# A change to a kernel

A Trainium2 kernel in raw Bass. Each change is traced through the code before it is run; then its result is given, and at the end why.

## The inputs

From the reference program:

~~~python
D_MODEL = 2048
BATCH = 1
SEQ = 512
DEPTH = 1
D_MIX = D_MODEL
D_LRU = D_MIX // 2
N_LRU_BLOCKS = 16
LRU_BLOCK = D_LRU // N_LRU_BLOCKS
CONV_WIDTH = 4
LRU_C = 8.0
D_ATT = D_MIX - D_LRU
ATT_HEAD_DIM = 128
N_ATT_HEADS = D_ATT // ATT_HEAD_DIM
Q_BLOCK = 128
D_FF = 4 * D_MODEL
N_MOD = 6
EPS = 1e-6
D_IN_PROJ = 2 * D_LRU + 3 * D_ATT + N_ATT_HEADS
kernel_name = "hymba_rglru_fox_sandwich_adaln"
_drawn_inputs = setup_inputs
def setup_inputs(seed: int = 0) -> dict:
    key = jax.random.key(seed)
    ks = jax.random.split(key, 24)
    L, D = DEPTH, D_MODEL
    nrm = jax.random.normal
    def gain(k, n):
        return 1.0 + 0.05 * nrm(k, (L, n), jnp.float32)
    a0 = jax.random.uniform(ks[12], (L, D_LRU), jnp.float32, minval=0.9, maxval=0.999)
    return {
        "x": nrm(ks[0], (BATCH, SEQ, D), jnp.float32),
        "c": nrm(ks[1], (BATCH, D), jnp.float32),
        "w_ada": 0.5 * nrm(ks[2], (L, D, N_MOD * D), jnp.float32) * D ** -0.5,
        "b_ada": 0.01 * nrm(ks[3], (L, N_MOD * D), jnp.float32),
        "g_pre_mix": gain(ks[4], D),
        "g_post_mix": gain(ks[5], D),
        "g_pre_mlp": gain(ks[6], D),
        "g_post_mlp": gain(ks[7], D),
        "w_in": nrm(ks[8], (L, D, D_IN_PROJ), jnp.float32) * D ** -0.5,
        "conv_w": nrm(ks[9], (L, CONV_WIDTH, D_LRU), jnp.float32) * CONV_WIDTH ** -0.5,
        "conv_b": 0.01 * nrm(ks[10], (L, D_LRU), jnp.float32),
        "w_rg": nrm(ks[11], (L, N_LRU_BLOCKS, LRU_BLOCK, LRU_BLOCK), jnp.float32) * LRU_BLOCK ** -0.5,
        "b_rg": 0.01 * nrm(ks[13], (L, D_LRU), jnp.float32),
        "w_ig": nrm(ks[14], (L, N_LRU_BLOCKS, LRU_BLOCK, LRU_BLOCK), jnp.float32) * LRU_BLOCK ** -0.5,
        "b_ig": 0.01 * nrm(ks[15], (L, D_LRU), jnp.float32),
        "lru_lambda": jnp.log(a0) - jnp.log1p(-a0),
        "b_forget": jax.random.uniform(ks[16], (L, N_ATT_HEADS), jnp.float32, minval=1.0, maxval=4.0),
        "g_lru_out": gain(ks[17], D_LRU),
        "g_att_out": gain(ks[18], D_ATT),
        "w_out": nrm(ks[19], (L, D_MIX, D), jnp.float32) * D_MIX ** -0.5,
        "w_ff1": nrm(ks[20], (L, D, D_FF), jnp.float32) * D ** -0.5,
        "w_ff2": nrm(ks[21], (L, D_FF, D), jnp.float32) * D_FF ** -0.5,
    }
def setup_inputs(seed=0):
    import zlib
    import numpy as np
    out = dict(_drawn_inputs(seed))
    spreads = {}
    factors = {'b_ada': 3.546,
     'g_pre_mix': 3.179,
     'g_post_mix': 3.594,
     'g_pre_mlp': 3.634,
     'g_post_mlp': 3.89,
     'conv_b': 8.0,
     'b_rg': 57.955,
     'b_ig': 48.554,
     'g_lru_out': 5.506,
     'g_att_out': 5.555}
    for name, (base, spread) in spreads.items():
        noise = np.random.default_rng([zlib.crc32(name.encode()), seed]).standard_normal(out[name].shape)
        drawn = base * np.exp(spread * noise) if base else spread * noise
        out[name] = __import__('jax').numpy.asarray(drawn.astype(out[name].dtype))
    for name, factor in factors.items():
        out[name] = (out[name] * factor).astype(out[name].dtype)
    return out
~~~

## The kernel

This version passes the check below. Parts that the changes do not touch are left out, as marked.

~~~python
from contextlib import ExitStack
import concourse.bass as bass
from concourse import mybir
F32 = mybir.dt.float32
F32R = mybir.dt.float32r
ALU = mybir.AluOpType
ACT = mybir.ActivationFunctionType
AX = mybir.AxisListType.X
P = 128
EPS = 1e-6
LRU_C = 8.0
MASKED = -1e30
RING = 4
COLS = 512
LAG = 3
TAKE_LAG = 2
def hybrid_layer(nc, x, c, w_ada, b_ada, g_pre_mix, g_post_mix, g_pre_mlp, g_post_mlp, w_in, conv_w, conv_b,
                 w_rg, b_rg, w_ig, b_ig, lru_lambda, b_forget, g_lru_out, g_att_out, w_out, w_ff1, w_ff2, out):
    S, D = x.shape[1], x.shape[2]
# ... lines 20 to 29 left out
    FT = FF // P
    assert (S, D, DH, KT, NT, CT, FT, CW, HEADS, LB) == (512, 2048, 128, 16, 4, 8, 4, 4, 8, 64)
    x2 = x.rearrange("b s d -> (b s) d")
    out2 = out.rearrange("b s d -> (b s) d")
    w_ada2, w_in2, w_out2, w_ff12, w_ff22 = (w.rearrange("l k n -> (l k) n") for w in (w_ada, w_in, w_out, w_ff1, w_ff2))
    PASSES = [(4, 0, 2), (5, 2, 4), (None, 4, 8)]
    FIRST_UNITS, P_UNIT, Q_UNIT, BACK_UNIT = [], {}, {}, {}
    for which, (_, j0, j1) in enumerate(PASSES):
        for j in range(j0, j1):
            if which:
                BACK_UNIT[j] = len(FIRST_UNITS)
                FIRST_UNITS.append((which, j - j0))
            P_UNIT[j] = len(FIRST_UNITS)
            FIRST_UNITS.append((which, j))
            Q_UNIT[j] = len(FIRST_UNITS)
            FIRST_UNITS.append((None, j))
    assert len(BACK_UNIT) == 6
    DONE_PAIRS = {gi: j1 for gi, _, j1 in PASSES if gi is not None}
    V_FROM = [DONE_PAIRS.get(gi, 0) for gi in range(8)]
    START = [8 * gi - sum(V_FROM[:gi]) for gi in range(9)]
    U_LAST = len(FIRST_UNITS)
    U_PROJ = U_LAST + 2
    U_ATT = U_PROJ + START[8]
    U_OUT = U_ATT + HEADS
    U_MLP = U_OUT + 24
# ... lines 55 to 61 stand in the diff
        stream.append(("w", n))
        ada_of[n] = []
        for _ in range(ada_after(n)):
            a = len(ada_pos)
            ada_of[n].append(a)
            ada_pos[a] = len(stream)
            stream.append(("ada", a))
    POS_MLP = len(stream)
    assert len(ada_pos) == 16 * 8
    HALVES = KT
    PRODUCTS = 14
    W_BEFORE = [1, 1, 1, 1, 1, 1, 1, 1, 1, 1, 2, 2, 2, 0]
    W_MADE = {1: 2, 3: 3, 5: 4, 7: 5, 9: 6, 10: 7, 11: 8, 13: 9}
    assert sum(W_BEFORE) == HALVES
    A11, S_1, S_2, S_4, S_3, A12, A22 = range(7)
    SUM_OF = {1: 1, 2: 2, 4: 3, 6: 4}
    READS_BEFORE = [0, 1, 2, 3, 4, 6, 7]
    LAST = CHUNKS - 1
    LAST_ORDER = (0, 3, 1, 2)
    LAST_COLS = (0, 2, 1, 3)
    SUMS_AT = {14: 0, 20: 1, 26: 2, 28: 3, 33: 4, 36: 5, 40: 6, 45: 7, 52: 8, 57: 9}
    SUMS_IN = {0: 3, 1: 7, 2: 2, 3: 3, 4: 6, 5: 7, 6: 1, 7: 3, 8: 5, 9: 7}
# ... lines 84 to 89 stand in the diff
        return pos % RING, 16 * (pos // RING + 1)
    def unit(n):
        return (*place(main_pos[n]), n % RING)
    def lo_count(n):
        return n + 1
    with ExitStack() as ctx:
        def sb(name, shape, dt=F32):
            return ctx.enter_context(nc.sbuf_tensor(name, shape, dt))
        def sem(name):
            return ctx.enter_context(nc.semaphore(name))
        def overlay(*specs):
            with ExitStack() as phase:
                return [phase.enter_context(nc.sbuf_tensor(n, s, d)) for n, s, d in specs]
        stat = sb("stat", [P, 96])
        raw = sb("raw", [P, RING, 2 * COLS])
        w_hi = sb("w_hi", [P, RING, 2 * COLS], F32R)
        w_lo = sb("w_lo", [P, RING, 2 * COLS], F32R)
        ident = sb("ident", [P, P])
        ones = sb("ones", [P, P])
        causal = sb("causal", [P, P])
        vrow = sb("vrow", [P, P])
        vcol = sb("vcol", [P, 112])
        acc = sb("acc", [P, 2, COLS])
        acc_init = sb("acc_init", [P, COLS])
        g_row = sb("g_row", [P, COLS])
        ssq = sb("ssq", [P, COLS])
        cc = sb("cc", [P, 4, KT])
        A1, S1, A2, S2 = (sb(n, [P, KT]) for n in ("A1", "S1", "A2", "S2"))
        lam = sb("lam", [P, 8, CT])
        wf_raw = sb("wf_raw", [P, KT, HEADS])
        bf = sb("bf", [HEADS, 1])
        eps = sb("eps", [P, 1])
        mod = sb("mod", [P, 4])
        sb("to_line", [P, 56])
        G_PRE_MIX, G_PRE_MLP, CONVW, CONVB, B_RG, B_IG, LAMBDA, G_LRU, G_ATT = 0, 16, 32, 64, 72, 80, 88, 96, 104
        h_hi, x_tok, gst0, xnT, gst1, junk = overlay(
            ("h_hi", [P, KT, COLS], F32R), ("x_tok", [P, NT, D], F32), ("gst0", [P, 8, 2, 256], F32),
            ("xnT", [P, KT, COLS], F32), ("gst1", [P, 8, 2, 256], F32), ("junk", [P, D], F32))
        _, h_lo, hs, rg, ig, ut, wrg, wig, a_sq, sq = overlay(
            ("pad2", [P, KT, COLS], F32), ("h_lo", [P, KT, COLS], F32R), ("hs", [P, CT, COLS], F32),
            ("rg", [P, CT, COLS], F32), ("ig", [P, CT, COLS], F32), ("ut", [P, CT, COLS], F32),
            ("wrg", [P, CT, P], F32), ("wig", [P, CT, P], F32), ("a_sq", [P, 2, COLS], F32), ("sq", [P, COLS], F32))
        yl_hi, yl_lo, ya_hi, ya_lo, yacc, qT, kT, vv, LP, PT, nF, nFm = overlay(
            ("yl_hi", [P, CT, COLS], F32R), ("yl_lo", [P, CT, COLS], F32R), ("ya_hi", [P, HEADS, COLS], F32R),
            ("ya_lo", [P, HEADS, COLS], F32R), ("yacc", [P, NT, 2, COLS], F32), ("qT", [P, HEADS, S], F32),
# ... lines 135 to 140 stand in the diff
            ("xr2", [P, D], F32), ("x1diag", [P, NT, P], F32), ("junk2", [P, COLS], F32), ("yq", [P, 2, COLS], F32),
            ("pad8", [P, 352], F32), ("w1_raw", [P, 2, 2 * COLS], F32))
        x1r, G2, junk3, gated = overlay(("x1r", [P, NT, D], F32), ("G2", [P, D], F32), ("junk3", [P, 2, COLS], F32),
                                        ("gated", [P, 2, 2, COLS], F32))
        junk_x1, = overlay(("junk_x1", [P, D], F32))
        _, op_hi, s_tmp, _, op_lo, u_raw = overlay(
            ("pad5", [P, 64 * 256], F32), ("op_hi", [P, 7, 2, 256], F32R), ("s_tmp", [P, 2, 256], F32),
            ("pad6", [P, 32 * 256], F32), ("op_lo", [P, 7, 2, 256], F32R), ("u_raw", [P, FT, COLS], F32))
        acc_odd = sq
# ... lines 150 to 155 stand in the diff
            return rows[:, t, :].rearrange("p (s r c) -> p s r c", s=2, r=2)[:, :, part, :]
        def rest(t, r):
            return y2[:, t, LAST_COLS[2 + r] * COLS:(LAST_COLS[2 + r] + 1) * COLS]
        def u_block(i):
            k0, t0 = {A11: (0, 0), S_3: (0, 0), A12: (2, 0), A22: (2, 256)}[i]
            return u_raw[:, k0:k0 + 2, t0:t0 + 256]
        with ExitStack() as whole:
            banks = [whole.enter_context(nc.psum_tensor(f"bank{b}", [P, COLS], F32)) for b in range(8)]
        pairs = [ctx.enter_context(nc.psum_tensor(f"pair{b}", [P, 2, COLS], F32)) for b in range(4)]
        SET_P, SET_Q = banks[:4], banks[4:]
        f_scr = nc.dram_tensor("f_scratch", [HEADS, S], F32, kind="Internal").ap()
        k_scr = nc.dram_tensor("k_scratch", [2 * 4, P, S], F32, kind="Internal").ap()
        x1_scr = nc.dram_tensor("x1_scratch", [S, D], F32, kind="Internal").ap()
        gate_scr = nc.dram_tensor("gate_scratch", [2, D], F32, kind="Internal").ap()
        raw_in = [sem(f"raw_in{i}") for i in range(RING)]
        hi_ready = sem("hi_ready")
        lo_ready = sem("lo_ready")
        unit_used = sem("unit_used")
        ada_used = sem("ada_used")
        vec_in, c_in, bf_in, wf_in, gw_in = (sem(n) for n in ("vec_in", "c_in", "bf_in", "wf_in", "gw_in"))
# ... lines 176 to 182 stand in the diff
        acc_read = sem("acc_read")
        mod_read = sem("mod_read")
        gain_in = sem("gain_in")
        gate_ready = sem("gate_ready")
        const_ready = sem("const_ready")
        vec_turned, vcol_ready = sem("vec_turned"), sem("vcol_ready")
        c_exp, dve_step, act_step, pool_step = (sem(n) for n in ("c_exp", "dve_step", "act_step", "pool_step"))
        lam_exp, kp_ready = sem("lam_exp"), sem("kp_ready")
        x_ssq, x_std, x_scaled, xt_done, xt_copied = (sem(n) for n in ("x_ssq", "x_std", "x_scaled", "xt_done", "xt_copied"))
        h_hi_ready, h_sum, h_lo_ready = (sem(n) for n in ("h_hi_ready", "h_sum", "h_lo_ready"))
        u_copied, conv_done, z_done, sig_done = (sem(n) for n in ("u_copied", "conv_done", "z_done", "sig_done"))
        decay_ready, m_ready, root_ready, ix_ready, bx_ready, scan_done, gelu_done, y_done, ssq_done = (
            sem(n) for n in ("decay_ready", "m_ready", "root_ready", "ix_ready", "bx_ready", "scan_done", "gelu_done",
                             "y_done", "ssq_done"))
        q_copied, k_copied, v_copied = sem("q_copied"), sem("k_copied"), sem("v_copied")
        wf_zero, wf_hi_ready, wf_lo_ready, f_done, f_read, f_exp = (
            sem(n) for n in ("wf_zero", "wf_hi_ready", "wf_lo_ready", "f_done", "f_read", "f_exp"))
        nf_ready, nf_stored, nfm_ready = sem("nf_ready"), sem("nf_stored"), sem("nfm_ready")
        nf_in = [sem(f"nf_in{i}") for i in range(2)]
        row_done, row_std, row_ready = sem("row_done"), sem("row_std"), sem("row_ready")
        yl_hi_ready, yl_lo_ready = sem("yl_hi_ready"), sem("yl_lo_ready")
        score_done, score_read, neg_max, exp_done, prob_ready, pt_done, pt_copied, pv_done = (
            sem(n) for n in ("score_done", "score_read", "neg_max", "exp_done", "prob_ready", "pt_done", "pt_copied", "pv_done"))
        ya_sq, ya_hi_ready, ya_lo_ready, att_ssq = (sem(n) for n in ("ya_sq", "ya_hi_ready", "ya_lo_ready", "att_ssq"))
        half_copied, y_sum, y_sq, y_gated = (sem(n) for n in ("half_copied", "y_sum", "y_sq", "y_gated"))
# ... lines 208 to 256 left out
        def _(sp):
# ... lines 258 to 268 left out
            def source(n):
                if n < U_LAST:
# ... lines 271 to 273 left out
                    gi = PASSES[which][0]
                    return rows(w_in2, pair * 2 * P, 0 if gi is None else D_LRU + gi * COLS)
                if n < U_PROJ:
                    return rows(w_in2, (n - U_LAST) * 8 * P, (CT - 1) * P, 8, P)
                if n < U_ATT:
                    g = max(gi for gi in range(8) if START[gi] <= n - U_PROJ)
                    v = n - U_PROJ - START[g] + V_FROM[g]
# ... lines 281 to 306 left out
            def load(pos):
                slot, _ = place(pos)
# ... lines 309 to 406 left out
        def _(pe):
# ... lines 408 to 411 left out
            def feature_major(bank_of, w, act_hi, act_lo, kt, n_kt, blocks=range(4), first=0, free=None):
                hi, lo = w
                for m in blocks:
                    for what in (free or {}).get(m, []):
                        pe.wait_ge(*what)
                    b, cols = bank_of[m], slice(m * P, (m + 1) * P)
                    pe.matmul(b[:, :], lo[:, cols], act_hi[:, kt, :], start=(kt == first), stop=False)
                    pe.matmul(b[:, :], hi[:, cols], act_lo[:, kt, :], start=False, stop=False)
                    last = pe.matmul(b[:, :], hi[:, cols], act_hi[:, kt, :], start=False, stop=(kt == n_kt - 1))
                return last
            def token_major(bank_of, w, act_hi, act_lo, kt, n_kt, tiles=range(NT), free=None):
                hi, lo = w
                for t in tiles:
                    for what in (free or {}).get(t, []):
                        pe.wait_ge(*what)
                    b, tok = bank_of[t], slice(t * P, (t + 1) * P)
                    pe.matmul(b[:, :], act_lo[:, kt, tok], hi, start=(kt == 0), stop=False)
                    pe.matmul(b[:, :], act_hi[:, kt, tok], lo, start=False, stop=False)
                    last = pe.matmul(b[:, :], act_hi[:, kt, tok], hi, start=False, stop=(kt == n_kt - 1))
                return last
            def sums_ready(m):
                if m < 8:
                    pe.wait_ge(sums_added, m + 1)
                else:
                    pe.wait_ge(ada_used, 8 * (m - 7))
# ... lines 437 to 443 stand in the diff
                        last = pe.transpose(bank[:, b * P:(b + 1) * P], block_, ident[:, :])
                last.then_inc(acc_read, 1)
# ... lines 446 to 452 stand in the diff
                for t in range(NT):
                    last = pe.matmul(bank[:, t:t + 1], ssq[:, t * P:(t + 1) * P], ones[:, 0:1], start=True, stop=True)
                last.then_inc(row_done, 1)
            pe.wait_ge(const_ready, 1)
            for t in range(NT):
                pe.wait_ge(x_scaled, t + 1)
                if t >= 2:
                    pe.wait_ge(xt_copied, 4 * (t - 1))
                for kt in range(KT):
                    last = pe.transpose(banks[4 * (t % 2) + kt // 4][:, kt % 4 * P:(kt % 4 + 1) * P],
                                        x_tok[:, t, kt * P:(kt + 1) * P], ident[:, :])
                    if kt % 4 == 3:
                        last.then_inc(xt_done, 1)
            pe.wait_ge(const_ready, 2)
            pe.wait_ge(vec_in, 16 * 9)
            pe.wait_ge(xt_copied, KT)
            pe.transpose(banks[7][:, 0:112], vrow[0:112, :], ident[0:112, 0:112]).then_inc(vec_turned, 1)
            pe.wait_ge(vcol_ready, 1)
            column_job(0, banks[7])
            def first_unit(n, k):
                which, pair = FIRST_UNITS[n]
                if k == 0:
                    unit_ready(n)
                    if which and pair == 0:
                        pe.wait_ge(spilled, 4 * which)
# ... lines 478 to 509 left out
            def scores(h):
# ... lines 511 to 517 left out
                for i in (1, 0, 2, 3):
                    n_keys = (i + 1) * P
                    b, c0 = SCORE_AT[i]
                    last = pe.matmul(b[:, c0:c0 + n_keys], qT[:, h, i * P:(i + 1) * P], kT[:, h, 0:n_keys], start=True, stop=True)
                    if i != 0:
                        last.then_inc(score_done, 1)
            GATES_AFTER = {U_PROJ: [0], U_PROJ + 1: [1], U_PROJ + 2: [2], U_PROJ + 3: [3], U_PROJ + 5: [4, 5], U_PROJ + 7: [6, 7]}
# ... lines 525 to 532 left out
            for gi in range(8):
                bank_of = (SET_P, SET_Q)[(gi + gi // 6) % 2]
                free = sums_taken(bank_of, START[gi])
                if gi == 0:
                    pe.wait_ge(u_copied, 4)
                elif gi == 1:
                    free = {m: [(sig_done, 13 + m)] for m in range(4)}
                elif gi in (2, 3):
                    pe.wait_ge(gelu_done, 4 * (gi - 1))
                elif gi in (4, 5):
                    pe.wait_ge(q_copied, 4 * (gi - 3))
                else:
                    if gi == 6:
# ... lines 546 to 554 left out
                for v in range(V_FROM[gi], 8):
                    n = U_PROJ + START[gi] + v - V_FROM[gi]
                    unit_ready(n)
                    for k in range(2):
                        w = w_tile(n % RING, k)
                        opens = free if 2 * v + k == 2 * V_FROM[gi] else None
                        if gi < 6:
                            last = feature_major(bank_of, w, h_hi, h_lo, 2 * v + k, KT, first=2 * V_FROM[gi], free=opens)
# ... lines 563 to 567 left out
                    if n - U_PROJ in SUMS_AT:
                        for s, count in {1: [(gelu_done, 4)], 2: [(gelu_done, 8)], 3: [(q_copied, 4)], 4: [(q_copied, 8)],
                                         5: [(k_copied, 4)], 6: [(k_copied, 8)], 7: [(v_copied, 4)]}[gi]:
                            pe.wait_ge(s, count)
                        cg = SUMS_AT[n - U_PROJ]
                        (column_job if cg in COLUMNS else row_job)(8 + cg, banks[SUMS_IN[cg]])
                    if gi == 6 and v == 6:
                        pe.wait_ge(ssq_done, CT)
                        stats_job(banks[2])
                    if gi == 7 and v == 5:
# ... lines 578 to 678 left out
            for t in range(NT):
                pe.wait_ge(x1diag_ready, t + 1)
                spread = pe.matmul(SET_Q[3][:, t * P:(t + 1) * P], ones[:, :], x1diag[:, t, :], start=True, stop=True)
            spread.then_inc(rstd_spread, 1)
            def w1_piece(ck, q, blocks=range(FT), relu_before={}):
# ... lines 684 to 688 left out
                for m in blocks:
                    if m in relu_before:
                        pe.wait_ge(relu_done, relu_before[m])
                    b, cols = pairs[m // 2][:, m % 2, :], slice(m * P, (m + 1) * P)
# ... lines 693 to 698 left out
            def product(ck, n, first=False):
# ... lines 700 to 709 left out
                bank = pairs[2 + (i + r) % 2]
                fresh = i in (0, 1, 5, 6)
                for k in range(2):
                    hi, lo = w_tile(n % 2, k)
                    for tt in range(2):
                        tok = slice(tt * P, (tt + 1) * P)
                        pe.matmul(bank[:, tt, :], op_lo[:, i, k, tok], hi, start=(fresh and k == 0), stop=False, skip_group_check=True)
                        pe.matmul(bank[:, tt, :], op_hi[:, i, k, tok], lo, start=False, stop=False, skip_group_check=True)
                        last = pe.matmul(bank[:, tt, :], op_hi[:, i, k, tok], hi, start=False, stop=(k == 1), skip_group_check=True)
                last.then_inc(product_done, 1)
            def iteration(ck, first=False):
                q = 0
                for n in range(PRODUCTS):
                    for _ in range(W_BEFORE[n]):
# ... lines 724 to 766 left out
            def last_unit(e, t, bank):
                half = e % 2
                i, tok = ((A11, A12), (S_1, A22))[t // 2][half], slice(t % 2 * P, (t % 2 + 1) * P)
                for k in range(2):
                    hi, lo = w_tile((2, 3, 0, 1)[e % 4], k)
                    pe.matmul(bank, op_lo[:, i, k, tok], hi, start=(half == 0 and k == 0), stop=False)
                    pe.matmul(bank, op_hi[:, i, k, tok], lo, start=False, stop=False)
                    done = pe.matmul(bank, op_hi[:, i, k, tok], hi, start=False, stop=(half == 1 and k == 1))
# ... lines 775 to 794 left out
        def _(act):
# ... lines 796 to 800 left out
            def hi_part(n):
# ... lines 802 to 805 left out
                cells = slice(0, 2 * width(n))
# ... lines 807 to 839 left out
            def spill(which):
# ... lines 841 to 843 left out
                kept = slice(4 * which, 4 * which + 4)
                for m in range(4):
                    act.activation(xnT[:, 4 * which + m, :], banks[m][:, :], ACT.Copy).then_inc(spilled, 1)
                act.wait_ge(spilled, 4 * (which + 1))
                act.dma_start(k_scr[kept].rearrange("m p n -> p m n"), xnT[:, kept, :]).then_inc(spill_stored, 16)
# ... lines 849 to 862 left out
            def sigmoids(ch):
                act.wait_ge(z_done, ch + 1)
                act.wait_ge(spill_stored, 32)
# ... lines 866 to 879 left out
            def gelu(ch):
                act.wait_ge(unit_used, U_PROJ + (8 if ch < 4 else 16))
# ... lines 882 to 889 left out
            for n in range(U_LAST, U_ATT + LAG):
                hi_part(n)
                if n == U_ATT:
                    act.wait_ge(unit_used, U_ATT - 4)
                    for ch in range(CT):
                        act.activation(yl_hi[:, ch, :], hs[:, ch, :], ACT.Copy, scale=col(G_LRU, ch)).then_inc(yl_hi_ready, 1)
                    exps(0)
                done = n - LAG + 1
                if done == U_LAST:
                    act.wait_ge(unit_used, U_LAST)
                    for ch in range(CT - 1):
                        copy_u(ch)
                if done == U_PROJ:
                    act.wait_ge(unit_used, U_PROJ)
                    copy_u(CT - 1)
                e = n - U_PROJ
                for ch in {3: [0], 4: [1], 5: [2], 6: [3], 8: [4, 5], 10: [6, 7]}.get(e, []):
                    sigmoids(ch)
                for ch in {7: [0, 1, 2, 3], 11: [4, 5], 12: [6, 7]}.get(e, []):
                    decay(ch)
                if e == 13:
                    for ch in range(CT):
                        root(ch)
                if e == 14:
                    for ch in range(4):
                        gelu(ch)
# ... lines 916 to 922 stand in the diff
                for gi in (2, 3):
                    if done == U_PROJ + START[gi + 1]:
# ... lines 925 to 931 stand in the diff
                if e == START[6] + 3:
                    act.wait_ge(f_done, 1)
                    act.wait_ge(bf_in, 16)
                    act.wait_ge(ssq_done, CT)
                    act.activation(ut[0:HEADS, 0, :], banks[0][0:HEADS, :], ACT.Identity, bias=bf[:, :]).then_inc(f_read, 1)
                    act.wait_ge(f_read, 1)
                    step(act.activation(ut[0:HEADS, 1, :], ut[0:HEADS, 0, :], ACT.Abs))
                    act.activation(ut[0:HEADS, 2, :], ut[0:HEADS, 1, :], ACT.Exp, scale=-1.0).then_inc(f_exp, 1)
                if e == START[7] + 1:
                    act.wait_ge(row_done, 1)
                    act.activation(stat[:, RL:RL + NT], banks[2][:, 0:NT], ACT.Sqrt, bias=eps[:, :], scale=1.0 / D_LRU).then_inc(row_std, 1)
                for gi in (6, 7):
                    if done == U_PROJ + START[gi + 1]:
                        act.wait_ge(unit_used, done)
                        act.wait_ge(nf_stored, 16)
                        for t in range(NT):
                            act.activation(vv[:, t, (gi - 6) * COLS:(gi - 5) * COLS], banks[(4, 0)[gi - 6] + t][:, :],
                                           ACT.Copy).then_inc(v_copied, 1)
            def copy_pt(h):
                if h:
                    act.wait_ge(pv_done, h)
                for e, (b, c0, width, dst) in enumerate(((banks[6], 0, 2 * P, PT_AT[2]), (banks[5], 0, 4 * P, PT_AT[1]),
                                                         (banks[4], 0, 4 * P, PT_AT[0]))):
                    act.wait_ge(pt_done, 3 * h + e + 1)
# ... lines 956 to 987 left out
            def mix_evacuation(r):
                g, half = REST[r]
                cols = slice(g * COLS, (g + 1) * COLS)
# ... lines 991 to 1154 left out
            def final_square(g, t):
# ... lines 1156 to 1158 left out
                cols = slice(LAST_COLS[g] * COLS, (LAST_COLS[g] + 1) * COLS)
# ... lines 1160 to 1177 left out
                               scale=1.0 / D).then_inc(fin_std, 1)
        @block.vector
        def _(dve):
            steps = [0]
            def step(ins):
                ins.then_inc(dve_step, 1)
                steps[0] += 1
                dve.wait_ge(dve_step, steps[0])
            def lo_part(n):
                slot, _, s = unit(n)
                dve.wait_ge(hi_ready, n + 1)
                cells = slice(0, 2 * width(n))
                dve.tensor_tensor(w_lo[:, s, cells], raw[:, slot, cells], w_hi[:, s, cells].bitcast(F32), ALU.subtract).then_inc(lo_ready, 1)
            def log1p_part(e, d, s, s2, q):
                step(dve.tensor_scalar(d, e, 2.0, None, ALU.add))
                step(dve.reciprocal(d, d))
                step(dve.tensor_tensor(s, e, d, ALU.mult))
                step(dve.tensor_tensor(s2, s, s, ALU.mult))
                step(dve.tensor_scalar(q, s2, 1.0 / 17, None, ALU.mult))
                for k in range(7, 0, -1):
                    step(dve.scalar_tensor_tensor(q, q, 1.0 / (2 * k + 1), s2, ALU.add, ALU.mult))
                step(dve.scalar_tensor_tensor(q, q, 1.0, s, ALU.add, ALU.mult))
            dve.wait_ge(c_exp, 1)
            step(dve.tensor_scalar(cc[:, 1, :], cc[:, 1, :], 1.0, None, ALU.add))
# ... lines 1202 to 1213 stand in the diff
                        dve.wait_ge(acc_first, m - 7)
                    elif r == len(rows) - 1:
                        ins.then_inc(used, 1)
                        dve.wait_ge(used, count)
                    else:
                        step(ins)
            def start_sums(j, q):
                dve.wait_ge(gst_in[q], 32 * (j + 1))
                even, odd = acc[:, j % 2, :], acc_odd[:, :]
                for r in range(4):
                    k, row = 4 * q + r, gst[q][:, r].rearrange("p a b -> p (a b)")
                    c_k = cc[:, 2, k:k + 1]
                    if k == 0:
                        dve.wait_ge(init_in, 32 * (j + 1))
                        if j >= 2:
                            dve.wait_ge(acc_read, j - 1)
                        ins = dve.scalar_tensor_tensor(even, row, c_k, acc_init[:, :], ALU.mult, ALU.add)
                    elif k == 1:
                        if j:
                            dve.wait_ge(sums_added, j)
                        ins = dve.tensor_scalar(odd, row, c_k, None, ALU.mult)
                    else:
                        dve.wait_ge(row_added, 16 * j + k - 1)
                        a = odd if k % 2 else even
# ... lines 1238 to 1247 left out
            def take_start(j):
                dve.wait_ge(acc_read, j + 1)
                step(dve.scalar_tensor_tensor(A1[:, 2 * j:2 * j + 2], banks[7][:, 0:2], 1.0, col(G_PRE_MIX, 2 * j, 2), ALU.add, ALU.mult))
                dve.tensor_copy(S1[:, 2 * j:2 * j + 2], banks[7][:, 2:4]).then_inc(mod_read, 1)
            def take_columns(cg, bank):
                dve.wait_ge(acc_read, 8 + cg + 1)
                by_block = bank[:, :].rearrange("p (b n) -> p b n", n=P)
# ... lines 1255 to 1262 left out
            def take_gate(cg, bank):
                q = ROWS[cg]
                dve.wait_ge(acc_read, 8 + cg + 1)
                dve.wait_ge(gain_in, 16 * (q + 1))
                dve.tensor_tensor(g_row[:, 0:P], bank[:, 0:P], g_row[:, 0:P], ALU.mult).then_inc(gate_ready, 1)
# ... lines 1268 to 1306 left out
                                                   ALU.mult, ALU.add)
                    if d < CW - 1:
                        step(ins)
                    else:
                        ins.then_inc(conv_done, 1)
            def one_minus_square(ch):
                dve.wait_ge(decay_ready, ch + 1)
                dve.scalar_tensor_tensor(ut[:, ch, :], a_sq[:, ch % 2, :], 1.0, ut[:, ch, :], ALU.add, ALU.mult).then_inc(m_ready, 1)
            def recurrence(ch):
                dve.wait_ge(root_ready, ch + 1)
                dve.wait_ge(ix_ready, ch + 1)
                dve.tensor_tensor(ig[:, ch, :], ut[:, ch, :], ig[:, ch, :], ALU.mult).then_inc(bx_ready, 1)
                dve.wait_ge(bx_ready, ch + 1)
                dve.tensor_tensor_scan(hs[:, ch, :], rg[:, ch, :], ig[:, ch, :], 0.0, ALU.mult, ALU.add).then_inc(scan_done, 1)
            def gate(ch):
                dve.wait_ge(gelu_done, ch + 1)
                dve.wait_ge(scan_done, ch + 1)
                dve.tensor_tensor(hs[:, ch, :], hs[:, ch, :], ut[:, ch, :], ALU.mult).then_inc(y_done, 1)
            def forget():
                dve.wait_ge(f_exp, 1)
                t = lambda i: ut[0:HEADS, i, :]
                log1p_part(t(2), t(3), t(4), t(5), t(6))
                step(dve.tensor_scalar(t(3), t(0), -1.0, 0.0, ALU.mult, ALU.max))
                step(dve.scalar_tensor_tensor(t(4), t(6), 2.0, t(3), ALU.mult, ALU.add))
                step(dve.memset(t(5), 1.0))
# ... lines 1332 to 1338 stand in the diff
            def lru_low(ch):
                dve.wait_ge(yl_hi_ready, ch + 1)
                dve.wait_ge(unit_used, U_ATT - 3 + ch // 2)
                dve.scalar_tensor_tensor(yl_lo[:, ch, :], hs[:, ch, :], col(G_LRU, ch), yl_hi[:, ch, :].bitcast(F32),
                                         ALU.mult, ALU.subtract).then_inc(yl_lo_ready, 1)
            def softmax_rows(h):
                dve.wait_ge(nf_in[h % 2], 16 * (h // 2 + 1))
                dve.wait_ge(nfm_ready, h + 1)
                for e, i in enumerate((1, 0, 2, 3)):
                    if i != 0:
                        dve.wait_ge(score_done, 3 * h + {1: 1, 2: 2, 3: 3}[i])
                    else:
                        dve.wait_ge(score_done, 3 * h + 2)
                    b, c0 = SCORE_AT[i]
                    L = LP[:, LP_AT[i]:LP_AT[i] + (i + 1) * P]
                    nF0 = nF[:, h % 2, i * P:i * P + 1]
                    if i:
                        dve.scalar_tensor_tensor(L[:, 0:i * P], nF[:, h % 2, 0:i * P], nF0, b[:, c0:c0 + i * P], ALU.subtract, ALU.add)
                    step(dve.scalar_tensor_tensor(L[:, i * P:], nFm[:, i * P:(i + 1) * P], nF0, b[:, c0 + i * P:c0 + (i + 1) * P],
                                                  ALU.subtract, ALU.add))
                    dve.tensor_reduce(stat[:, NM + i:NM + i + 1], L, AX, ALU.max, negate=True).then_inc(neg_max, 1)
                dve.wait_ge(exp_done, 4 * (h + 1))
                step(dve.reciprocal(stat[:, ES:ES + NT], stat[:, ES:ES + NT]))
                for i in (3, 2, 1, 0):
                    L = LP[:, LP_AT[i]:LP_AT[i] + (i + 1) * P]
                    dve.tensor_scalar(L, L, stat[:, ES + i:ES + i + 1], None, ALU.mult).then_inc(prob_ready, 1)
            for n in range(U_LAST, U_ATT + LAG):
                lo_part(n)
                for a in ada_of[n]:
                    ada_unit(a)
                if n == U_ATT:
                    softmax_rows(0)
                for ch in {U_ATT + 1: range(4), U_ATT + 2: range(4, CT)}.get(n, ()):
                    lru_low(ch)
                e = n - U_PROJ
                if 0 <= e < CT:
                    conv(e)
                for ch in {7: [0, 1, 2, 3], 12: [4, 5, 6, 7]}.get(e, []):
                    one_minus_square(ch)
                if e in (14, 15):
                    for ch in range(4 * (e - 14), 4 * (e - 13)):
                        recurrence(ch)
                if e == 18:
                    for ch in range(4):
                        gate(ch)
# ... lines 1384 to 1390 stand in the diff
                for gi in (4, 5):
                    if e - LAG + 1 == START[gi + 1]:
                        add_keys(gi)
                if e == START[6] + 3:
                    forget()
                if e - TAKE_LAG in SUMS_AT:
                    take_sums(SUMS_AT[e - TAKE_LAG])
                if e == START[7] + 2:
                    dve.wait_ge(row_std, 1)
                    dve.reciprocal(stat[:, RL:RL + NT], stat[:, RL:RL + NT]).then_inc(row_ready, 1)
            def head_low(h):
                dve.wait_ge(ya_hi_ready, h + 1)
                dve.scalar_tensor_tensor(ya_lo[:, h, :], banks[7][:, :], col(G_ATT, h), ya_hi[:, h, :].bitcast(F32),
                                         ALU.mult, ALU.subtract).then_inc(ya_lo_ready, 1)
            for h in range(HEADS):
                if h:
                    softmax_rows(h)
                    head_low(h - 1)
                lo_part(U_ATT + LAG + h)
                for a in ada_of[U_ATT + LAG + h]:
                    ada_unit(a)
            head_low(HEADS - 1)
            def sum_y(r, t):
                g = REST[r][0]
                cols = slice(g * COLS, (g + 1) * COLS)
                dve.scalar_tensor_tensor(yg[:, t, cols], (SET_P, SET_Q)[r % 2][t][:, :], stat[:, RA + t:RA + t + 1],
                                         yacc[:, t, g, :] if g < 2 else yg[:, t, cols], ALU.mult, ALU.add).then_inc(y_sum, 1)
            def gate_y(r, t):
                g = REST[r][0]
                cols = slice(g * COLS, (g + 1) * COLS)
# ... lines 1421 to 1450 left out
            def gate_last(t):
                cols = slice(REST[last][0] * COLS, (REST[last][0] + 1) * COLS)
# ... lines 1453 to 1467 left out
            for t in range(NT):
# ... lines 1469 to 1480 left out
                for g in range(4):
                    cols = slice(g * COLS, (g + 1) * COLS)
# ... lines 1483 to 1490 left out
            def first_low(k):
                dve.wait_ge(w1_hi, 1)
                part = slice(k * COLS, (k + 1) * COLS)
# ... lines 1494 to 1602 left out
            def gate_out(g, t):
                dve.wait_ge(f_ssq, 4 * g + t + 1)
                cols = slice(LAST_COLS[g] * COLS, (LAST_COLS[g] + 1) * COLS)
# ... lines 1606 to 1635 left out
            def add_out(g, th):
                dve.wait_ge(unit_done, 2 * g + 2)
                cols = slice(LAST_COLS[g] * COLS, (LAST_COLS[g] + 1) * COLS)
# ... lines 1639 to 1657 left out
            def close_rest(t, r):
# ... lines 1659 to 1661 left out
                cols = slice(LAST_COLS[2 + r] * COLS, (LAST_COLS[2 + r] + 1) * COLS)
# ... lines 1663 to 1686 left out
        def _(pool):
# ... lines 1688 to 1692 left out
            pool.memset(ones[:, :], 1.0).then_inc(const_ready, 1)
            pool.memset(eps[:, :], EPS).then_inc(const_ready, 1)
            pool.memset(acc_init[:, :], 0.0).then_inc(const_ready, 1)
            pool.memset(g_row[:, :], 0.0).then_inc(const_ready, 1)
            pool.affine_select(out=causal[:, :], in_=causal[:, :], compare_op=ALU.is_ge, fill=MASKED, base=0,
                               pattern=[[-1, P]], channel_multiplier=1).then_inc(pool_step, 1)
            for row, v, tall in ((G_PRE_MIX, g_pre_mix, KT), (G_PRE_MLP, g_pre_mlp, KT), (CONVB, conv_b, CT), (B_RG, b_rg, CT),
                                 (B_IG, b_ig, CT), (LAMBDA, lru_lambda, CT), (G_LRU, g_lru_out, CT), (G_ATT, g_att_out, CT)):
                pool.dma_start(vrow[row:row + tall, :], v.rearrange("l (r n) -> (l r) n", n=P)).then_inc(vec_in, 16)
            pool.dma_start(vrow[CONVW:CONVW + CW * CT, :], conv_w.rearrange("l w (r n) -> (l w r) n", n=P)).then_inc(vec_in, 16)
            pool.dma_start(bf[:, :], b_forget.rearrange("l h -> h l")).then_inc(bf_in, 16)
            pool.dma_start(wf_raw[:, :, :], w_in2[:, 2 * D_LRU + 3 * D_ATT:].rearrange("(k p) n -> p k n", p=P)).then_inc(wf_in, 16)
            pool.wait_ge(x_scaled, NT)
            pool.memset(wrg[:, :, :], 0.0).then_inc(gw_zero, 1)
            pool.memset(wig[:, :, :], 0.0).then_inc(gw_zero, 1)
            for ch in range(CT):
                pool.wait_ge(sig_done, 2 * ch + 2)
                pool.tensor_tensor(ig[:, ch, :], ig[:, ch, :], hs[:, ch, :], ALU.mult).then_inc(ix_ready, 1)
            for ch in range(CT):
                pool.wait_ge(y_done, ch + 1)
                if ch == 0:
                    pool.tensor_tensor(ssq[:, :], hs[:, ch, :], hs[:, ch, :], ALU.mult).then_inc(ssq_done, 1)
                else:
                    pool.wait_ge(ssq_done, ch)
                    pool.tensor_tensor(sq[:, :], hs[:, ch, :], hs[:, ch, :], ALU.mult).then_inc(pool_step, 1)
# ... lines 1718 to 1723 stand in the diff
                if h >= 2:
                    pool.wait_ge(neg_max, 4 * (h - 1))
                    pool.wait_ge(nfm_ready, h - 1)
                pool.dma_start(nF[:, h % 2, :], f_scr[h:h + 1, :].to_broadcast([P, S])).then_inc(nf_in[h % 2], 16)
            def mask_nf(h):
                pool.wait_ge(nf_in[h % 2], 16 * (h // 2 + 1))
                if h:
                    pool.wait_ge(neg_max, 4 * h)
                pool.tensor_tensor(nFm[:, :].rearrange("p (i k) -> p i k", k=P), nF[:, h % 2, :].rearrange("p (i k) -> p i k", k=P),
                                   causal[:, :].unsqueeze(1).to_broadcast([P, NT, P]), ALU.add).then_inc(nfm_ready, 1)
            def load_gain(q):
                if q:
                    pool.wait_ge(gate_stored, 16 * q)
                else:
                    pool.wait_ge(const_ready, 5)
                g = (g_post_mix, g_post_mlp)[q // 4]
                pool.dma_start(g_row[0:P:32, 0:P], g[:, q % 4 * COLS:(q % 4 + 1) * COLS].rearrange("o (b n) -> (o b) n", n=P)
                               ).then_inc(gain_in, 16)
            def store_gate(q):
                pool.wait_ge(gate_ready, q + 1)
                pool.dma_start(gate_scr[q // 4:q // 4 + 1, q % 4 * COLS:(q % 4 + 1) * COLS].rearrange("o (b n) -> (o b) n", n=P),
                               g_row[0:P:32, 0:P]).then_inc(gate_stored, 16)
            load_gain(0)
            store_gate(0)
# ... lines 1748 to 1829 left out
~~~

## The check

Each version is built for the chip and then run in the instruction-level simulator with its race detector on. The run must end, and the outputs must be finite and agree with the reference within bounds. A version can fail by a data race, a semaphore race, a deadlock, NaN or inf, wrong values, a read of memory that it has not written, or a refusal by the build. The simulator fills memory that was never written with NaN and refuses most reads of bytes that still belong to an earlier tile.

## Change 1, to the kernel above

~~~diff
--- before.py
+++ after.py
@@ -55,7 +55,7 @@
     REST = [(2, 0), (0, 1), (1, 1), (2, 1), (3, 0), (3, 1)]
     def ada_after(n):
         u = n - U_OUT
-        return (U_PROJ <= n) + (U_PROJ + 22 <= n < U_PROJ + 45) + (3 <= u < 23 and u % 4 != 2)
+        return (U_PROJ <= n) + (U_PROJ + 6 <= n < U_PROJ + 14 or U_PROJ + 22 <= n < U_PROJ + 24 or U_PROJ + 32 <= n < U_PROJ + 45) + (3 <= u < 23 and u % 4 != 2)
     stream, main_pos, ada_pos, ada_of = [], {}, {}, {}
     for n in range(U_MLP):
         main_pos[n] = len(stream)
@@ -84,6 +84,8 @@
     ADA_COL = [base * D + g * COLS for base in (4, 2, 3, 5) for g in range(4)]
     COLUMNS = {cg: i for i, cg in enumerate((0, 1, 2, 3, 8, 9, 10, 11))}
     ROWS = {cg: i for i, cg in enumerate((4, 5, 6, 7, 12, 13, 14, 15))}
+    ACC_AT = {m: (m - 6) % 3 if 8 <= m < 12 else m % 2 for m in range(24)}
+    READ_BY = {m: max([i + 1 for i in range(m) if ACC_AT[i] == ACC_AT[m]], default=0) for m in range(24)}
     def width(n):
         return 3 * P if n < U_LAST and FIRST_UNITS[n][0] is None else COLS
     def place(pos):
@@ -135,6 +137,7 @@
             ("kT", [P, HEADS, S], F32), ("vv", [P, NT, D_ATT], F32), ("LP", [P, 1280], F32), ("PT", [P, 1280], F32),
             ("nF", [P, 2, S], F32), ("nFm", [P, S], F32))
         _, x1T = overlay(("pad7", [P, KT, COLS], F32), ("x1T", [P, KT, COLS], F32))
+        _, acc_more = overlay(("pad9", [P, 142 * 256], F32), ("acc_more", [P, COLS], F32))
         *_, wf_hi, wf_lo = overlay(("pad3", [P, 128 * 256], F32), ("wf_hi", [P, KT, P], F32R), ("wf_lo", [P, KT, P], F32R))
         _, xr, yg, G1, xr2, x1diag, junk2, yq, _, w1_raw = overlay(
             ("pad4", [P, 64 * 256], F32), ("xr", [P, 2, D], F32), ("yg", [P, NT, D], F32), ("G1", [P, D], F32),
@@ -150,6 +153,8 @@
         gst = [(gst0, gst1)[q // 2][:, q % 2 * 4:q % 2 * 4 + 4] for q in range(4)]
         y2 = yg
         w2_x = acc[:, :, :].rearrange("p a b -> p (a b)")
+        def acc_of(m):
+            return acc_more[:, :] if ACC_AT[m] == 2 else acc[:, ACC_AT[m], :]
         def h_sum_of(kt):
             return x_tok[:, kt // 4, kt % 4 * COLS:(kt % 4 + 1) * COLS]
         def tile_cols(rows, t, part):
@@ -176,7 +181,8 @@
         x_in = [sem(f"x_in{t}") for t in range(NT)]
         gst_in = [sem(f"gst_in{i}") for i in range(4)]
         row_added = sem("row_added")
-        spilled, spill_stored, kt_in = sem("spilled"), sem("spill_stored"), sem("kt_in")
+        spilled, spill_stored = sem("spilled"), sem("spill_stored")
+        kt_in = [sem(f"kt_in{i}") for i in range(2)]
         sums_added = sem("sums_added")
         init_in = sem("init_in")
         acc_first = sem("acc_first")
@@ -437,7 +443,7 @@
             def column_job(m, bank):
                 sums_ready(m)
                 for b in range(4):
-                    block_ = acc[:, m % 2, b * P:(b + 1) * P]
+                    block_ = acc_of(m)[:, b * P:(b + 1) * P]
                     if m < 8:
                         last = pe.matmul(bank[:, b:b + 1], block_, ones[:, 0:1], start=True, stop=True)
                     else:
@@ -446,7 +452,7 @@
             def row_job(m, bank):
                 sums_ready(m)
                 for b in range(4):
-                    last = pe.matmul(bank[32 * b:32 * (b + 1), 0:P], ones[:, 0:32], acc[:, m % 2, b * P:(b + 1) * P],
+                    last = pe.matmul(bank[32 * b:32 * (b + 1), 0:P], ones[:, 0:32], acc_of(m)[:, b * P:(b + 1) * P],
                                      start=True, stop=True, tile_position=(0, 32 * b))
                 last.then_inc(acc_read, 1)
             def stats_job(bank):
@@ -916,7 +922,7 @@
                 if e == 18:
                     for ch in range(4, 8):
                         gelu(ch)
-                if e == 30:
+                if e == 34:
                     act.wait_ge(wf_in, 16)
                     act.wait_ge(wf_zero, 2)
                     act.activation(wf_hi[:, :, 0:HEADS], wf_raw[:, :, :], ACT.Copy).then_inc(wf_hi_ready, 1)
@@ -925,7 +931,8 @@
                         act.wait_ge(unit_used, done)
                         if gi == 2:
                             act.wait_ge(scan_done, CT)
-                            act.dma_start(kT[:, :, :], k_scr[:, :, :].rearrange("m p n -> p m n")).then_inc(kt_in, 16)
+                        keys = slice(4 * (gi - 2), 4 * (gi - 1))
+                        act.dma_start(kT[:, keys, :], k_scr[keys].rearrange("m p n -> p m n")).then_inc(kt_in[gi - 2], 16)
                         for m in range(4):
                             act.activation(qT[:, 4 * (gi % 2) + m, :], banks[4 * (gi % 2) + m][:, :], ACT.Copy,
                                            scale=DH ** -0.5).then_inc(q_copied, 1)
@@ -1202,12 +1209,13 @@
             step(dve.reciprocal(cc[:, 1, :], cc[:, 1, :]))
             step(dve.tensor_tensor(cc[:, 2, :], cc[:, 0, :], cc[:, 1, :], ALU.mult))
             def weigh_rows(m, k0, rows, used, count):
-                a = acc[:, m % 2, :]
+                a = acc_of(m)
                 for r, row in enumerate(rows):
                     k = k0 + r
                     if k == 0:
                         dve.wait_ge(init_in, 16 * (m + 9))
-                        dve.wait_ge(acc_read, m - 1)
+                        if READ_BY[m]:
+                            dve.wait_ge(acc_read, READ_BY[m])
                     ins = dve.scalar_tensor_tensor(a, row, cc[:, 2, k:k + 1], a if k else acc_init[:, :], ALU.mult, ALU.add)
                     if k == 0:
                         ins.then_inc(acc_first, 1)
@@ -1332,7 +1340,7 @@
                 dve.tensor_tensor_scan(t(7), t(5), t(4), 0.0, ALU.mult, ALU.add).then_inc(nf_ready, 1)
             def add_keys(gi):
                 dve.wait_ge(unit_used, U_PROJ + START[gi + 1])
-                dve.wait_ge(kt_in, 16)
+                dve.wait_ge(kt_in[gi - 4], 16)
                 for m in range(4):
                     k = kT[:, 4 * (gi % 2) + m, :]
                     dve.tensor_tensor(k, k, banks[4 * (gi % 2) + m][:, :], ALU.add).then_inc(k_copied, 1)
@@ -1384,7 +1392,7 @@
                 if e == 20:
                     for ch in range(4, 8):
                         gate(ch)
-                if e == 31:
+                if e == 35:
                     dve.wait_ge(wf_hi_ready, 1)
                     dve.tensor_tensor(wf_lo[:, :, 0:HEADS], wf_raw[:, :, :], wf_hi[:, :, 0:HEADS].bitcast(F32),
                                       ALU.subtract).then_inc(wf_lo_ready, 1)
@@ -1718,6 +1726,7 @@
                     pool.wait_ge(pool_step, 3 + ch)
                     pool.tensor_tensor(ssq[:, :], ssq[:, :], sq[:, :], ALU.add).then_inc(ssq_done, 1)
             pool.wait_ge(ssq_done, CT)
+            pool.wait_ge(acc_read, 12)
             pool.memset(wf_hi[:, :, :].bitcast(F32), 0.0).then_inc(wf_zero, 1)
             pool.memset(wf_lo[:, :, :].bitcast(F32), 0.0).then_inc(wf_zero, 1)
             def load_nf(h):
~~~

### Trace

**Step 1. Hunks in order.**
- `ada_after`: where extra ada units enter the stream, so raw slots, `ada_of`, `ada_used`.
- `ACC_AT`, `READ_BY`: accumulator slot and reuse count per m.
- `acc_more`: [P, 512] F32 at float 142*256 of the overlay region.
- `acc_of`: selects the accumulator.
- `kt_in`: one semaphore becomes two.
- `column_job`, `row_job`: read `acc_of(m)`.
- ACT: the wf_hi copy moves from e 30 to 34.
- ACT: the kT load splits in two, at gi 2 and gi 3.
- `weigh_rows`: new target and wait count.
- `add_keys`: waits `kt_in[gi - 4]`.
- DVE: wf_lo moves from e 31 to 35.
- Pool: `wait_ge(acc_read, 12)` before the wf memsets.

**Step 2. Does the ada total still meet the assert of 128?** FIRST_UNITS has 4 + 6 + 12 = 22 entries, so U_LAST = 22 and U_PROJ = 24. START is 0, 8, 16, 24, 32, 38, 42, 50, 58; U_ATT = 82, U_OUT = 90, U_MLP = 114. The base term gives 90. The middle term was 23 and is now 8 + 2 + 13 = 23. The last gives 20 - 5 = 15. The total is 128.

**Step 3. Are sums finished before PE reads them?** Cumulative ada units after e: 6 at e5, 8 at e6, 16 at e10, 22 at e13, 24 at e15, 30 at e21, 32 at e22, 34 at e23, 40 at e29, 42 at e31, 48 at e34, 56 at e38, 64 at e42, 68 at e44, 72 at e48, 80 at e56. The jobs stand at e14, 20, 26, 28, 33, 36, 40, 45, 52, 57. Each comes after its total, and `sums_ready` waits `ada_used, 8 * (m - 7)` anyway. PE is not left waiting for a later DVE iteration.

**Step 4. Slot reuse.** ACC_AT: 8→2, 9→0, 10→1, 11→2, 12→0, 13→1, then parity. READ_BY: m 8→0, 9→7, 10→8, 11→9, 12→10, 13→11, 14→13, 15→14, 23→22. Jobs run on PE in order of m, so `acc_read >= i + 1` means job i has read. m=12 reuses slot 0 last held by m=9, which needs 10. m=13 needs job 10, giving 11. Each count matches the true last reader. For m=8 the wait vanishes: does any earlier job read slot 2? Jobs 0 to 7 use slots 0 and 1 only, so none does.

**Step 5. Do the DVE waits form a cycle with PE?** m=11 begins with a=24 at e16 and waits for job 8 at PE e14. That job waits `gelu_done, 4`, from ACT e14. The old code also waited for 9 at e16, for m=10. m=12 begins at e23 and needs job 9 (e20), behind `gelu_done, 8` from ACT e18; the recurrences were issued at DVE e14 and e15. m=13 begins at e30 and needs job 10 (e26), behind `q_copied, 4` from ACT e26, whose waits are `unit_used, 48` and `scan_done, 8`. m=14 at e35 needs job 12 at e33, as before. Every awaited PE unit precedes the DVE position, so its `lo_part` is already issued. No cycle appears in the printed lines.

**Step 6. Which bytes does `acc_more` share?** It covers floats 36352 to 36864.
- First overlay: 8192 + 8192 + 4096 + 8192 + 4096 + 2048 = 34816, below it.
- Second: pad2 and h_lo end at 16384, hs 20480, rg 24576, ig 28672, ut 32768, wrg 33792, wig 34816, a_sq 35840, sq 36352. It starts exactly where `sq`, also `acc_odd`, ends.
- Attention: LP ends 34048, PT 35328, nF 36352, nFm 36864. `nFm` is the same range.
- wf: wf_hi 32768 to 34816, wf_lo to 36864. The last four blocks of `wf_lo` share it.
- `u_raw` (32256 to 40448) and `w1_raw` (35168 to 37216) also cross it, but belong to the later MLP.

No new peak of memory arises.

**Step 7. Is the `wf_lo` memset ordered after `acc_more`'s last use?** The last user is m=11, whose job raises `acc_read` to 12. Pool waits for 12 before both memsets. PE waited for `ada_used` 32 before job 11, so DVE's writes are ordered as well. The increment is on the last transpose, and the Trainium skill's TensorE page says matmuls complete in program order. DVE's wf_lo write follows ACT's copy, which waits `wf_zero, 2`. Pool's `mask_nf` comes later on Pool, so `nFm` is also behind job 11; its separation from wf_lo's PE reads lies in unprinted, unchanged lines.

**Step 8. Can Pool's new wait hang?** Job 11 is at PE e28. ACT's wait for `wf_zero` was at e30; it is now at e34. Job 11 needs DVE through e22 and `q_copied` 4 from ACT e26. None needs Pool beyond `ssq_done`, and `y_done` 8 comes from DVE e20. At ACT e34, `hi_part(58)` needs units only through about e30. PE e33 waits `q_copied, 8`, which ACT supplies at e34 after the wf copy; that copy depends on PE e28. DVE e35 waits for that copy. `load_gain(0)` on Pool is delayed, but `take_gate` for cg 4 at DVE e35 depends on it only forwards. No loop closes. The PE use of wf is in a left-out line; its result in bank 0 is awaited at ACT e45.

**Step 9. kT halves.** gi 2 loads rows 0:4 and gi 3 rows 4:8. `spill(0)` stored pass gi 4 in 0:4 and `spill(1)` pass gi 5 in 4:8. `add_keys(4)` uses m 0..3 with `kt_in[0]`; `add_keys(5)` uses 4..7 with `kt_in[1]`. Source and destination shapes agree. kT lies over `ig`; ACT took `scan_done, CT` at gi 2, before both loads. ACT also passed `spill_stored, 32` in `sigmoids`, so the DRAM bytes have landed. The second load goes out at e34 and is awaited at DVE e44. Each semaphore has one DMA of 16, so two DMAs cannot mix increments.

**Step 10. Operands.** `acc_more` is F32 SBUF, starting at partition 0 like `acc`. The DVE, transpose and matmul forms keep their shapes. m ≥ 12 in `row_job` stays in `acc`. k=0 writes all 512 columns from `acc_init` before anything reads the slot, so nothing unwritten is read. `acc_init` remains held by `init_in` and `acc_first`; its loads are in left-out lines.

**Step 11. Weighing.** No fault is found. The riskiest access is `acc_more` inside `wf_lo` and `nFm`; `pool.wait_ge(acc_read, 12)` closes it. The remaining doubt is unprinted SP loads or PE wf lines tied to the old positions. The forecast is that the version passes.

Verdict before the run: it passes the check (chance of passing: 87 in 100).

### Result

The version passed the check. It also gave the right result on a Trainium2 chip.

## Why change 1 passed

A near version failed with a semaphore race:

~~~text
SemaphoreRace: DVE (I-8818) waits for semaphore $124 kt_in >= 16, which can be met by Activation (I-6646) (incremented it to 16) and also by Activation (I-6679) (incremented it to 32): on hardware the wait may pass after either.
~~~

From that version to this one:

~~~diff
--- before.py
+++ after.py
@@ -182,5 +182,6 @@
         gst_in = [sem(f"gst_in{i}") for i in range(4)]
         row_added = sem("row_added")
-        spilled, spill_stored, kt_in = sem("spilled"), sem("spill_stored"), sem("kt_in")
+        spilled, spill_stored = sem("spilled"), sem("spill_stored")
+        kt_in = [sem(f"kt_in{i}") for i in range(2)]
         sums_added = sem("sums_added")
         init_in = sem("init_in")
@@ -932,5 +933,5 @@
                             act.wait_ge(scan_done, CT)
                         keys = slice(4 * (gi - 2), 4 * (gi - 1))
-                        act.dma_start(kT[:, keys, :], k_scr[keys].rearrange("m p n -> p m n")).then_inc(kt_in, 16)
+                        act.dma_start(kT[:, keys, :], k_scr[keys].rearrange("m p n -> p m n")).then_inc(kt_in[gi - 2], 16)
                         for m in range(4):
                             act.activation(qT[:, 4 * (gi % 2) + m, :], banks[4 * (gi % 2) + m][:, :], ACT.Copy,
@@ -1340,5 +1341,5 @@
             def add_keys(gi):
                 dve.wait_ge(unit_used, U_PROJ + START[gi + 1])
-                dve.wait_ge(kt_in, 16 * (gi - 3))
+                dve.wait_ge(kt_in[gi - 4], 16)
                 for m in range(4):
                     k = kT[:, 4 * (gi % 2) + m, :]
~~~

The easiest break is splitting one load of `kT` into two DMAs, issued by ACT at e = 26 (rows 0:4) and e = 34 (rows 4:8). No printed line makes ACT wait for the first before issuing the second. DVE consumes each half separately, in `add_keys(4)` at e = 40 and `add_keys(5)` at e = 44.

In the near version both DMAs incremented one `kt_in`, and `add_keys(4)` waited for `16 * (gi - 3)` = 16. The message names that wait, DVE I-8818, as met by I-6646 (to 16) or by I-6679 (to 32). That is the checker's rule, stated in the message. The Trainium skill's DMA page gives the hardware ground: completion is not FIFO per issuing engine, and with a shared semaphore the later DMA's early engine completions can fill the count.

Here `then_inc(kt_in[gi - 2], 16)` and `wait_ge(kt_in[gi - 4], 16)` leave one DMA per semaphore, so 16 means that this half has landed. The original kernel was protected by having only one load.

The other risk is `acc_more`, which lies inside `wf_lo` and `nFm`. `pool.wait_ge(acc_read, 12)` holds Pool's memset until job 11 has read, and `READ_BY` (8→0, 9→7, 10→8, 11→9, 12→10, 13→11) matches each slot's last reader. A kernel without that wait is not run.

The trace in hindsight. The forecast was right. Step 9 decided it for `kt_in`: "Each semaphore has one DMA of 16, so two DMAs cannot mix increments", which is what the near version lacked. Steps 4 and 7 close the new accumulator.

Step 6 has one false range, "`u_raw` (32256 to 40448)". The assert fixes FT at 4, so `u_raw` has 4 × 512 = 2048 floats and ends at 34304, short of `acc_more` at 36352. `w1_raw` (35168 to 37216) does cross it. The verdict is unaffected.

Steps 7, 8 and 10 leaned on left-out lines for PE's use of wf and for the `acc_init` loads. The pass settles these for the checker; the reported chip run adds only that its result was right.

To carry over. When one DMA is split into two whose halves are consumed separately, check whether both can be in flight on one semaphore; if so, a wait for the first 16 does not identify the first half. When a new buffer overlays a later phase's tensor, find the wait that puts its last reader before that tensor's first write.
